# A change to a kernel

A Trainium2 kernel in raw Bass. Each change is traced through the code before it is run; then its result is given, and at the end why.

## The inputs

From the reference program:

~~~python
D_MODEL = 2048
BATCH = 1
SEQ = 512
DEPTH = 1
D_RNN = 2048
RNN_BLOCKS = 16
RNN_BLOCK = D_RNN // RNN_BLOCKS
RNN_CONV = 4
LRU_C = 8.0
D_CONV = 2048
CONF_WIDTH = 31
MEM_LEN = 256
XA_HEADS = 4
XA_HEAD_DIM = D_MODEL // XA_HEADS
N_KEYS = 128
N_EXPERTS = N_KEYS * N_KEYS
PEER_HEADS = 8
PEER_KEY_DIM = 128
PEER_HALF = PEER_KEY_DIM // 2
PEER_TOPK = 16
PEER_HK = PEER_HEADS * PEER_TOPK
PEER_TOKEN_BLOCK = 128
DN_ALPHA = (2 * DEPTH) ** 0.25
DN_BETA = (8 * DEPTH) ** -0.25
LN_EPS = 1e-5
IN_WIDTH = 2 * D_RNN + 2 * D_CONV + 2 * D_MODEL
IN_SPLITS = (D_RNN, 2 * D_RNN, 2 * D_RNN + D_CONV, 2 * D_RNN + 2 * D_CONV, 2 * D_RNN + 2 * D_CONV + D_MODEL)
kernel_name = 'hybrid_rglru_conformer_peer_deepnorm'
~~~

The reference program's inputs, by name, type and shape:

~~~text
x: float32 [1, 512, 2048]
mem: float32 [1, 256, 2048]
w_in: float32 [1, 2048, 12288]
b_in: float32 [1, 12288]
rnn_conv_w: float32 [1, 4, 2048]
rnn_conv_b: float32 [1, 2048]
rnn_w_a: float32 [1, 16, 128, 128]
rnn_b_a: float32 [1, 2048]
rnn_w_x: float32 [1, 16, 128, 128]
rnn_b_x: float32 [1, 2048]
rnn_lambda: float32 [1, 2048]
w_rnn_out: float32 [1, 2048, 2048]
conf_dw_w: float32 [1, 31, 2048]
conf_dw_b: float32 [1, 2048]
conf_ln_g: float32 [1, 2048]
conf_ln_b: float32 [1, 2048]
w_conf_out: float32 [1, 2048, 2048]
b_conf_out: float32 [1, 2048]
w_mix_out: float32 [1, 2048, 2048]
ln1_g: float32 [1, 2048]
ln1_b: float32 [1, 2048]
xa_w_q: float32 [1, 2048, 2048]
xa_w_k: float32 [1, 2048, 2048]
xa_w_v: float32 [1, 2048, 2048]
xa_w_o: float32 [1, 2048, 2048]
ln2_g: float32 [1, 2048]
ln2_b: float32 [1, 2048]
peer_w_q: float32 [1, 2048, 1024]
peer_sub_keys: float32 [1, 2, 128, 64]
peer_u: float32 [1, 16384, 2048]
peer_v: float32 [1, 16384, 2048]
ln3_g: float32 [1, 2048]
ln3_b: float32 [1, 2048]
~~~

## The kernel

This version passes the check below. Parts that the changes do not touch are left out, as marked.

~~~python
from contextlib import ExitStack
import concourse.bass as bass
from concourse import mybir
F32 = mybir.dt.float32
F32R = mybir.dt.float32r
U32 = mybir.dt.uint32
ACT = mybir.ActivationFunctionType
ALU = mybir.AluOpType
AX_X = mybir.AxisListType.X
P = 128
D = 2048
T = 512
KC = D // P
HALF = KC // 2
WH = HALF * P
M = 256
RNN_K, CONF_K = 4, 31
HEADS, HD = 4, 512
HC = HD // P
PH, NK, TOPK, PKH = 8, 128, 16, 64
HK = PH * TOPK
N_EXPERTS = NK * NK
TT = T // P
GT = 64
# ... lines 25 to 27 left out
EG = N_EXPERTS // D
ECH = N_EXPERTS // P
# ... lines 30 to 39 left out
BASE = {}
_at = 0
for _name, _n in STAGE_CHUNKS:
    BASE[_name] = 2 * _at
    _at += _n
HALVES = 2 * _at
AHEAD_LOAD, AHEAD_SPLIT = 4, 2
class Steps:
    def __init__(self, sem, names):
        self.sem, self.names, self.at = sem, names.split(), 0
    def one(self, name):
        assert self.names[self.at % len(self.names)] == name, (name, self.names[self.at % len(self.names)])
        self.at += 1
        return 1
    def now(self, name, i=0):
        return i * len(self.names) + (len(self.names) + self.names.index(name) + 1)
    def before(self, name, i=0):
        return i * len(self.names) + (self.names.index(name) + 1)
    def all(self, n):
        return (n + 1) * len(self.names)
def build(nc, wstream, x_t, mem_t, vecs, gates_w, ident_d, keys_t, out):
    top = ExitStack()
    with top:
        def sb(name, shape, dt=F32, ctx=top):
            return ctx.enter_context(nc.sbuf_tensor(name, shape, dt))
        def sem(name, ctx=top):
            return ctx.enter_context(nc.semaphore(name))
        psum = top.enter_context(nc.psum_tensor("psum", [P, 8, 512], F32))
        vec = sb("vec", [P, NCOLS])
        hb_in = sb("hb_in", [P, 6 * KC])
        hb_ax = sb("hb_ax", [P, 2 * KC])
        nsp = sb("nsp", [P, KC])
        hcw = sb("hcw", [P, CONF_K * KC])
# ... lines 73 to 76 left out
        zero = sb("zero", [P, 1])
        kv_d = nc.dram_tensor("kv_scratch", (2 * KC, P, M), F32).ap()
        conf_d = nc.dram_tensor("conf_scratch", (KC, P, T), F32).ap()
        act_d = nc.dram_tensor("expert_act_scratch", (ECH, P, T), F32).ap()
        gate_d = nc.dram_tensor("gate_scratch", (T // GT, P, ECH, GT), F32).ap()
        loaded = [sem(f"weights_loaded{i}") for i in range(4)]
        hi_made = sem("weights_hi_made")
        split = sem("weights_split")
        raw_free = sem("weights_raw_free")
        used = sem("weights_used")
        alone = sem("wait_passed")
        def hold(eng, s, value):
            eng.wait_ge(s, value)
            eng.sem_inc(alone, 1)
        res = sb("res", [P, KC * T])
        wctx = top.enter_context(ExitStack())
        w_raw = [sb(f"w_raw{i}", [P, WH], ctx=wctx) for i in range(2)]
        w_hi = [sb(f"w_hi{i}", [P, WH], F32R, ctx=wctx) for i in range(2)]
        w_lo = [sb(f"w_lo{i}", [P, WH], F32R, ctx=wctx) for i in range(2)]
        stream = wstream.rearrange("h p n -> h p n")
# ... lines 97 to 106 stand in the diff
            pool.wait_ge(split, g + 1)
            pool.sem_inc(raw_free, 1)
        def loads(sp, name, n_chunks):
            first, last = BASE[name] + AHEAD_LOAD, min(BASE[name] + 2 * n_chunks + AHEAD_LOAD, HALVES)
# ... lines 111 to 125 stand in the diff
                for k in range(HALF):
                    kk = half * HALF + k
                    wh, wl = (w[half][:, k * P:(k + 1) * P] for w in (w_hi, w_lo))
                    xh, xl = (a[:, kk * n:(kk + 1) * n] for a in (act_hi, act_lo))
                    pe.matmul(psum[:, bank, 0:n], wh, xh, start=(kk == 0), stop=False)
# ... lines 131 to 138 stand in the diff
            return (vec if t is None else t)[:, bass.ds(c + ((COLS[name] if t is None else 0) + k), 1)]
        a_hi = sb("a_hi", [P, KC * T], F32R, ctx=wctx)
# ... lines 141 to 148 stand in the diff
        x_lo = sb("x_lo", [P, KC * T], F32R, ctx=xctx)
        tile = [res[:, k * T:(k + 1) * T] for k in range(KC)]
        const_in, c_d, c_a, c_p = sem("const_in"), sem("c_dve"), sem("c_act"), sem("c_pool")
        mem_in = sem("mem_in")
        with nc.Block() as block:
# ... lines 154 to 165 left out
            def _(pool):
                pool.sem_inc(raw_free, 2)
                pool.memset(zero[:, :], 0.0).then_inc(c_p, 1)
                pool.memset(ones[:, :], 1.0 / D).then_inc(c_p, 1)
                pool.iota(iota_u[:, :], [[1, P]], base=0, channel_multiplier=0).then_inc(c_p, 1)
                pool.wait_ge(c_p, 3)
                for g in range(AHEAD_SPLIT):
                    split_half(pool, g, 0, g)
            @block.tensor
            def _(pe):
                pe.sem_inc(used, 2)
            @block.scalar
            def _(act):
                act.wait_ge(c_d, 1)
                act.activation(tile[8][:, 0:KC], tile[9][:, 0:KC], ACT.Exp, scale=-1.0).then_inc(c_a, 1)
                act.wait_ge(c_d, 3)
                act.activation(tile[11][:, 0:KC], tile[10][:, 0:KC], ACT.Ln).then_inc(c_a, 1)
                act.wait_ge(mem_in, 16)
                act.activation(x_hi[:, 0:KC * M], res[:, 0:KC * M], ACT.Copy).then_inc(c_a, 1)
            @block.vector
            def _(dve):
# ... lines 187 to 217 left out
                done(dve.tensor_tensor(x_lo[:, 0:KC * M], res[:, 0:KC * M], x_hi[:, 0:KC * M].bitcast(F32),
                                       ALU.subtract))
        with ExitStack() as ctx:
            kv_out = sem("kv_out", ctx)
            A = Steps(sem("kv_evacuated", ctx), "copy0 copy1")
            sent = [sem(f"kv_sent{i}", ctx) for i in range(2)]
            with nc.Block() as block:
                @block.sync
                def _(sp):
# ... lines 227 to 233 stand in the diff
                        for b in range(2):
                            pe.wait_ge(A.sem, A.before(f"copy{b}", i))
                            gemm(pe, b, x_hi, x_lo, i * 4 + (BASE["kv"] + 2 * b), M)
                @block.scalar
                def _(act):
                    act.sem_inc(A.sem, 2)
                    for b in range(2):
# ... lines 241 to 248 stand in the diff
                            act.dma_start(kv_d[bass.ds(i * 2 + b, 1)].rearrange("a p n -> (a p) n"),
                                          tile[8 + b][:, 0:M]).then_inc(sent[b], 16)
                    for b in range(2):
                        act.wait_ge(sent[b], (KC + 1) * 16)
        def split_x(read_scale, from_dram):
            with ExitStack() as ctx:
# ... lines 255 to 257 left out
                with nc.Block() as block:
                    @block.sync
                    def _(sp):
                        if from_dram:
                            sp.dma_start(res[:, :], x_t).then_inc(arrived, 16)
                    Q = KC * T // 4
                    @block.scalar
                    def _(act):
                        if from_dram:
                            act.wait_ge(arrived, 16)
                        for q in range(4):
                            act.activation(x_hi[:, q * Q:(q + 1) * Q], res[:, q * Q:(q + 1) * Q], ACT.Copy,
                                           scale=read_scale).then_inc(hi_done, 1)
                    @block.vector
                    def _(dve):
                        for q in range(4):
                            dve.wait_ge(hi_done, q + 1)
                            dve.scalar_tensor_tensor(x_lo[:, q * Q:(q + 1) * Q], res[:, q * Q:(q + 1) * Q],
                                                     read_scale, x_hi[:, q * Q:(q + 1) * Q].bitcast(F32),
# ... lines 277 to 353 stand in the diff
                s = lambda n: sem(f"{name}_{n}", ctx)
                shift = sb(f"{name}_shift", [P, T], ctx=ctx)
                y = [sb(f"{name}_y{b}", [P, T], ctx=ctx) for b in range(B if silu or turned_out is not None else 0)]
                outs = [sb(f"{name}_out{b}", [P, T], ctx=ctx)[:, :] for b in range(B if turned_out is not None else 0)]
                pe_sem, sqrt_done, st = s("pe"), s("sqrt"), s("stats")
                each = lambda *names: " ".join(f"{n}{b}" for n in names for b in range(B))
                V = Steps(s("dve"), each("scale", "shift") + (" " + each("gate") if silu else "")
                          + ("" if turned_out is not None else " " + each("lo")))
# ... lines 362 to 368 left out
                sent = [s(f"sent{b}") for b in range(B)]
                with nc.Block() as block:
# ... lines 371 to 432 left out
                    def _(dve):
# ... lines 434 to 448 left out
                        with dve.Fori(0, KC // B) as i:
# ... lines 450 to 462 left out
                            if turned_out is None:
                                for b in range(B):
                                    at = bass.ds(i * (B * T) + b * T, T)
# ... lines 466 to 471 left out
        def gated_out(name, gate_col, add_conf):
            with ExitStack() as ctx:
                th = sb(f"{name}_th", [P, T], ctx=ctx)
                yb = sb(f"{name}_y", [P, T], ctx=ctx)
                A = Steps(sem(f"{name}_act", ctx), "th y")
                V = Steps(sem(f"{name}_dve", ctx), "gate join")
                moved = sem(f"{name}_moved", ctx)
                with nc.Block() as block:
                    @block.sync
                    def _(sp):
# ... lines 482 to 488 stand in the diff
                            pe.wait_ge(A.sem, A.before("th", c))
                            gemm(pe, 0, x_hi, x_lo, c * 4 + BASE[name])
                            pe.wait_ge(A.sem, A.before("y", c))
                            gemm(pe, 1, a_hi, a_lo, c * 4 + (BASE[name] + 2))
                    @block.scalar
                    def _(act):
                        act.sem_inc(A.sem, 2)
                        if not add_conf:
                            act.sem_inc(moved, 16)
                        with act.Fori(0, KC) as c:
                            hold(act, V.sem, V.before("join", c))
# ... lines 500 to 508 stand in the diff
                            else:
                                act.activation(yb[:, :], psum[:, 1, :], ACT.Identity, bias=col("b_out", c))\
                                   .then_inc(A.sem, A.one("y"))
                                hold(act, V.sem, V.now("join", c))
                                act.dma_start(conf_d[bass.ds(c, 1)].rearrange("a p n -> (a p) n"), tile_in[:, :])\
# ... lines 514 to 523 left out
                                   .then_inc(V.sem, V.one("gate"))
                                dve.wait_ge(V.sem, V.now("gate", c))
                                dve.tensor_tensor(chunk(res, c), yb[:, :], tile_in[:, :], ALU.add)\
                                   .then_inc(V.sem, V.one("join"))
                            else:
                                dve.scalar_tensor_tensor(tile_in[:, :], th[:, :], 1.0, yb[:, :], ALU.add, ALU.mult)\
                                   .then_inc(V.sem, V.one("gate"))
                                dve.wait_ge(V.sem, V.now("gate", c))
                                dve.sem_inc(V.sem, V.one("join"))
# ... lines 533 to 554 left out
                def _(pool):
                    splits(pool, "lru", 2 * KC)
# ... lines 557 to 569 left out
                        ins.then_inc(E.sem, E.one("gates"))
# ... lines 571 to 579 left out
                        hold(act, V.sem, V.before("gate", c))
# ... lines 581 to 583 left out
                        hold(act, V.sem, V.before("lo", c))
# ... lines 585 to 595 left out
                        act.activation(chunk(a_hi, c), r, ACT.Copy).then_inc(A.sem, A.one("hi"))
# ... lines 597 to 607 left out
                        dve.wait_ge(V.sem, V.before("lo", c))
# ... lines 609 to 630 left out
                        step("gate", dve.scalar_tensor_tensor(gt, gt, 1.0, g, ALU.add, ALU.mult))
# ... lines 632 to 639 left out
                        dve.wait_ge(A.sem, A.now("hi", c))
                        after("r")
                        step("lo", dve.tensor_tensor(chunk(a_lo, c), r, chunk(a_hi, c).bitcast(F32), ALU.subtract))
# ... lines 643 to 645 left out
        def project(name, act_hi, act_lo, from_x):
            with ExitStack() as ctx:
                xr = [sb(f"{name}_x{b}", [P, T], ctx=ctx) for b in range(2)]
                V = Steps(sem(f"{name}_dve", ctx), "res0 lo0 total0 square0 res1 lo1 total1 square1")
                A = Steps(sem(f"{name}_act", ctx), "sq0 sq1")
                sq = tile_in
                x_in = [sem(f"{name}_in{b}", ctx) for b in range(2)]
                setup = sem(f"{name}_setup", ctx)
                with nc.Block() as block:
                    @block.sync
                    def _(sp):
# ... lines 657 to 663 stand in the diff
                            for b in range(2):
                                pe.wait_ge(V.sem, V.before(f"res{b}", i))
                                gemm(pe, b, act_hi, act_lo, i * 4 + (BASE[name] + 2 * b))
                    @block.scalar
                    def _(act):
                        act.sem_inc(A.sem, 2)
                        with act.Fori(0, KC // 2) as i:
                            for b in range(2):
                                if from_x:
                                    hold(act, V.sem, V.before(f"res{b}", i))
# ... lines 674 to 679 stand in the diff
                                   .then_inc(A.sem, A.one(f"sq{b}"))
                    @block.vector
                    def _(dve):
                        dve.sem_inc(V.sem, len(V.names))
                        dve.memset(total[:, :], 0.0).then_inc(setup, 1)
                        dve.memset(total2[:, :], 0.0).then_inc(setup, 1)
                        dve.wait_ge(setup, 2)
                        with dve.Fori(0, KC // 2) as i:
                            for b in range(2):
                                at = bass.ds(i * (2 * T) + b * T, T)
# ... lines 690 to 736 left out
                def _(pool):
                    splits(pool, "att", KC)
# ... lines 739 to 861 left out
        with ExitStack() as ctx:
            qt = sb("expert_q", [P, PH * T], ctx=ctx)
            keys = sb("sub_keys", [P, NK], ctx=ctx)
            A = Steps(sem("pq_act", ctx), "q0 q1")
# ... lines 866 to 868 left out
            with nc.Block() as block:
                @block.sync
                def _(sp):
                    sp.dma_start(keys[:, :], keys_t).then_inc(keys_in, 16)
# ... lines 873 to 879 stand in the diff
                        for b in range(2):
                            pe.wait_ge(A.sem, A.before(f"q{b}", i))
                            gemm(pe, b, a_hi, a_lo, i * 4 + (BASE["pq"] + 2 * b))
                    pe.wait_ge(keys_in, 16)
                    pe.wait_ge(A.sem, A.all(PH // 2))
                    for t in range(TT):
                        if t:
                            pe.wait_ge(S, t)
                        for h in range(PH):
                            for j in range(2):
                                half = slice(j * PKH, (j + 1) * PKH)
                                ins = pe.matmul(psum[:, 2 + 2 * j + h // 4, (h % 4) * P:(h % 4 + 1) * P],
                                                qt[half, h * T + t * P:h * T + (t + 1) * P], keys[half, :],
                                                start=True, stop=True)
                        ins.then_inc(E, 1)
                @block.scalar
                def _(act):
# ... lines 897 to 902 stand in the diff
                @block.vector
                def _(dve):
                    for t in range(TT):
                        dve.wait_ge(E, t + 1)
                        dve.tensor_copy(scores[:, t * D:(t + 1) * D].rearrange("p (b n) -> p b n", b=4),
                                        psum[:, 2:6, :]).then_inc(S, 1)
                    dve.wait_ge(S, TT)
# ... lines 910 to 984 left out
                def _(sp):
                    loads(sp, "pick", ECH // 2)
                @block.gpsimd
                def _(pool):
                    splits(pool, "pick", ECH // 2)
                @block.tensor
                def _(pe):
                    with pe.Fori(0, UP) as i:
                        for b in range(2):
                            up.dots(pe, b, i)
                @block.scalar
                def _(act):
                    up.start_act(act)
                    with act.Fori(0, UP) as i:
                        for b in range(2):
                            up.copy(act, b, i)
                        up.tanh_and_store(act, i, 0)
                    up.finish(act, UP)
# ... lines 1003 to 1078 left out
                def _(act):
                    act.activation(sums[:, :], sums[:, :], ACT.Exp).then_inc(s_exp, 1)
                    for k in range(2):
                        act.wait_ge(s_pe, k + 1)
                        act.activation(turned[k][:, :], psum[:, 2 + k, :], ACT.Copy).then_inc(s_hi, 1)
                    act.wait_ge(s_pe, 3)
                    act.activation(turned[2][:, :].bitcast(F32R), psum[:, 4, :], ACT.Copy).then_inc(s_hi, 1)
# ... lines 1086 to 1101 left out
                def _(pe):
                    for k, v in enumerate((key1, key2, sums)):
                        if k == 2:
                            pe.wait_ge(s_dve, 4)
                        for t in range(TT):
                            ins = pe.transpose(psum[:, 2 + k, t * P:(t + 1) * P], v[:, t * P:(t + 1) * P], ident[:, :])
                        ins.then_inc(s_pe, 1)
# ... lines 1109 to 1112 left out
        with ExitStack() as ctx:
# ... lines 1114 to 1120 left out
            gate_sent = sem("gate_sent", ctx)
            with nc.Block() as block:
                @block.sync
                def _(sp):
                    loads(sp, "gates", ECH // 2)
                @block.gpsimd
                def _(pool):
                    splits(pool, "gates", ECH // 2)
                @block.tensor
                def _(pe):
                    pe.sem_inc(E.sem, 2)
                    with pe.Fori(0, UP) as i:
                        for b in range(2):
# ... lines 1134 to 1136 left out
                            for j in range(NB):
                                at = slice(j * P, (j + 1) * P)
                                bank = psum[:, 2 + 2 * b + j // 4, (j % 4) * P:(j % 4 + 1) * P]
                                pe.matmul(bank, hot2[:, at], hot1h[:, at], start=True, stop=False)
                                ins = pe.matmul(bank, hot2[:, at], hot1l[:, at], start=False, stop=True)
                            ins.then_inc(E.sem, E.one(f"spread{b}"))
                @block.scalar
                def _(act):
                    up.start_act(act)
# ... lines 1146 to 1156 stand in the diff
                                        :, bass.ds(k * (2 * NB) + (NB * b + 4 * q), 4), :]
                                    act.activation(to, psum[:, 2 + 2 * b + q, :].rearrange("p (t e) -> p t e", t=4),
                                                   ACT.Copy).then_inc(C.sem, C.one(f"c{b}{q}"))
                            up.tanh_and_store(act, i, ECH // 2)
                        hold(act, C.sem, blk * (4 * PB) + (4 * PB + 4))
                        act.dma_start(gate_d[bass.ds(blk, 1)].rearrange("a p e t -> (a p) (e t)"), stage[:, :])\
                           .then_inc(gate_sent, 16)
# ... lines 1164 to 1166 left out
                def _(dve):
# ... lines 1168 to 1172 left out
                    with dve.Fori(0, UP) as i:
                        for b in range(2):
# ... lines 1175 to 1184 left out
                            dve.tensor_tensor(v3(hot1h[:, :]), v3(hot1[:, :]), of(g_hi), ALU.mult)\
                               .then_inc(H.sem, H.one(f"hi{b}"))
                            dve.tensor_tensor(v3(hot1l[:, :]), v3(hot1[:, :]), of(g_lo), ALU.mult)\
                               .then_inc(H.sem, H.one(f"lo{b}"))
                        up.gelu(dve, i)
                    dve.wait_ge(up.V.sem, up.V.all(UP))
                    dve.wait_ge(H.sem, H.all(UP))
# ... lines 1192 to 1263 stand in the diff
                    dve.sem_inc(S.sem, 2)
                    dve.tensor_scalar(res[:, :], res[:, :], ALPHA, None, ALU.mult).then_inc(setup, 1)
                    dve.memset(total[:, :], 0.0).then_inc(setup, 1)
# ... lines 1267 to 1295 stand in the diff
            A = Steps(sem("last_act", ctx), "sq0 sq1")
            V = Steps(sem("last_dve", ctx), "total0 square0 total1 square1")
            with nc.Block() as block:
                @block.scalar
                def _(act):
                    act.sem_inc(A.sem, 2)
                    with act.Fori(0, KC // 2) as i:
                        for b in range(2):
                            hold(act, V.sem, V.before(f"square{b}", i))
                            act.activation(sq[b][:, :], res[:, bass.ds(i * (2 * T) + b * T, T)], ACT.Square)\
                               .then_inc(A.sem, A.one(f"sq{b}"))
# ... lines 1307 to 1333 left out
    xr, gr, ca, cg, g_rnn, g_conf = (w[:, i * D:(i + 1) * D] for i in range(6))
# ... lines 1335 to 1363 left out
~~~

## The check

Each version is built for the chip and then run in the instruction-level simulator with its race detector on. The run must end, and the outputs must be finite and agree with the reference within bounds. A version can fail by a data race, a semaphore race, a deadlock, NaN or inf, wrong values, a read of memory that it has not written, or a refusal by the build. The simulator fills memory that was never written with NaN and refuses most reads of bytes that still belong to an earlier tile.

## Change 1, to the kernel above

~~~diff
--- before.py
+++ after.py
@@ -97,10 +97,19 @@
         def load_half(sp, g, s):
             hold(sp, raw_free, g + 1)
             sp.dma_start(w_raw[s % 2][:, :], stream[bass.ds(g, 1)].rearrange("a p n -> (a p) n")).then_inc(loaded[s], 16)
-        def split_half(pool, g, round_, s):
-            hold(pool, loaded[s], round_ * 16 + 16)
-            hold(pool, used, g + 1)
-            pool.tensor_tensor(w_hi[s % 2][:, :], w_raw[s % 2][:, :], zero[:, :].to_broadcast([P, WH]), ALU.add).then_inc(hi_made, 1)
+        def his(act, name, i, b):
+            for s in range(2):
+                ahead = BASE[name] + AHEAD_SPLIT + 2 * b + s
+                slot = ahead % 4
+                hold(act, loaded[slot], i * 16 + (ahead // 4 * 16 + 16))
+                hold(act, used, i * 4 + (ahead + 1))
+                act.activation(w_hi[slot % 2][:, :], w_raw[slot % 2][:, :], ACT.Copy).then_inc(hi_made, 1)
+        def split_half(pool, g, round_, s, hi_by_act=False):
+            if not hi_by_act:
+                hold(pool, loaded[s], round_ * 16 + 16)
+                hold(pool, used, g + 1)
+                pool.tensor_tensor(w_hi[s % 2][:, :], w_raw[s % 2][:, :], zero[:, :].to_broadcast([P, WH]), ALU.add)\
+                    .then_inc(hi_made, 1)
             pool.wait_ge(hi_made, g + 1)
             pool.tensor_tensor(w_lo[s % 2][:, :], w_raw[s % 2][:, :], w_hi[s % 2][:, :].bitcast(F32),
                                ALU.subtract).then_inc(split, 1)
@@ -111,15 +120,17 @@
             with sp.Fori(0, (last - first) // 4) as i:
                 for s in range(4):
                     load_half(sp, i * 4 + (first + s), s)
-        def splits(pool, name, n_chunks):
+        def splits(pool, name, n_chunks, hi_by_act=False, each=None):
             first, last = BASE[name] + AHEAD_SPLIT, min(BASE[name] + 2 * n_chunks + AHEAD_SPLIT, HALVES)
             n = (last - first) // 4
             with pool.Fori(0, n) as i:
                 for s in range(4):
                     slot = (AHEAD_SPLIT + s) % 4
-                    split_half(pool, i * 4 + (first + s), i + (first + s) // 4, slot)
+                    split_half(pool, i * 4 + (first + s), i + (first + s) // 4, slot, hi_by_act)
+                if each:
+                    each(i)
             for g in range(first + 4 * n, last):
-                split_half(pool, g, g // 4, g % 4)
+                split_half(pool, g, g // 4, g % 4, hi_by_act)
         def gemm(pe, bank, act_hi, act_lo, g, n=T, done=None):
             for half in range(2):
                 pe.wait_ge(split, g + (half + 1))
@@ -131,8 +142,6 @@
                     pe.matmul(psum[:, bank, 0:n], wh, xl, start=False, stop=False)
                     last = pe.matmul(psum[:, bank, 0:n], wl, xh, start=False, stop=(kk == KC - 1))
                 last.then_inc(used, 1)
-        def gemm_done(eng, g):
-            eng.wait_ge(used, g + 4)
         def chunk(t, c, n=T):
             return t[:, bass.ts(c, n)]
         def col(name, c, k=0, t=None):
@@ -141,8 +150,8 @@
         a_lo = sb("a_lo", [P, KC * T], F32R, ctx=wctx)
         total = sb("total", [P, T], ctx=wctx)
         total2 = sb("total2", [P, T], ctx=wctx)
-        rstd = sb("rstd", [P, T], ctx=wctx)
-        tile_in = sb("tile_in", [P, T], ctx=wctx)
+        work = sb("work", [P, 2 * T], ctx=wctx)
+        tile_in, rstd = work[:, 0:T], work[:, T:2 * T]
         xctx = ExitStack()
         wctx.enter_context(xctx)
         x_hi = sb("x_hi", [P, KC * T], F32R, ctx=xctx)
@@ -227,7 +236,7 @@
                     loads(sp, "kv", 2 * KC)
                 @block.gpsimd
                 def _(pool):
-                    splits(pool, "kv", 2 * KC)
+                    splits(pool, "kv", 2 * KC, hi_by_act=True)
                 @block.tensor
                 def _(pe):
                     with pe.Fori(0, KC) as i:
@@ -241,8 +250,9 @@
                         act.sem_inc(sent[b], 16)
                     with act.Fori(0, KC) as i:
                         for b in range(2):
-                            act.wait_ge(sent[b], i * 16 + 16)
-                            gemm_done(act, i * 4 + (BASE["kv"] + 2 * b))
+                            his(act, "kv", i, b)
+                            hold(act, sent[b], i * 16 + 16)
+                            act.wait_ge(used, i * 4 + (BASE["kv"] + 2 * b + 4))
                             act.activation(tile[8 + b][:, 0:M], psum[:, b, 0:M], ACT.Copy)\
                                .then_inc(A.sem, A.one(f"copy{b}"))
                             hold(act, A.sem, A.now(f"copy{b}", i))
@@ -277,77 +287,102 @@
                                                      ALU.mult, ALU.subtract).then_inc(lo_done, 1)
                         dve.wait_ge(lo_done, 4)
         split_x(1.0, True)
-        with ExitStack() as ctx0:
-            PAD = CONF_K - 1
-            with ExitStack() as ctx:
-                th = rstd
-                cab = sb("glu_ca", [P, T], ctx=ctx)
-                xp = sb("glu_padded", [P, PAD + T], ctx=ctx)
-                odd = sb("glu_odd", [P, T], ctx=ctx)
-                A = Steps(sem("glu_act", ctx), "th ca sq")
-                V = Steps(sem("glu_dve", ctx), "glu " + " ".join(f"tap{k}" for k in range(CONF_K)) + " join total total2")
-                setup = sem("glu_setup", ctx)
-                with nc.Block() as block:
-                    @block.sync
-                    def _(sp):
-                        loads(sp, "glu", 2 * KC)
-                    @block.gpsimd
-                    def _(pool):
-                        splits(pool, "glu", 2 * KC)
-                    @block.tensor
-                    def _(pe):
-                        with pe.Fori(0, KC) as c:
-                            pe.wait_ge(A.sem, A.before("th", c))
-                            gemm(pe, 0, x_hi, x_lo, c * 4 + BASE["glu"])
-                            pe.wait_ge(A.sem, A.before("ca", c))
-                            gemm(pe, 1, x_hi, x_lo, c * 4 + (BASE["glu"] + 2))
-                    @block.scalar
-                    def _(act):
-                        act.sem_inc(A.sem, len(A.names))
-                        with act.Fori(0, KC) as c:
-                            hold(act, V.sem, V.before("glu", c))
-                            gemm_done_alone = hold(act, used, c * 4 + (BASE["glu"] + 4))
-                            act.activation(th[:, :], psum[:, 0, :], ACT.Tanh, bias=col("", c, 3 * KC, hb_in),
-                                           scale=0.5).then_inc(A.sem, A.one("th"))
-                            hold(act, used, c * 4 + (BASE["glu"] + 6))
-                            act.activation(cab[:, :], psum[:, 1, :], ACT.Identity, bias=col("b_in", c, 2 * KC))\
-                               .then_inc(A.sem, A.one("ca"))
-                            hold(act, V.sem, V.now("join", c))
-                            act.activation(tile_in[:, :], chunk(res, c), ACT.Square).then_inc(A.sem, A.one("sq"))
-                    @block.vector
-                    def _(dve):
-                        dve.sem_inc(V.sem, len(V.names))
-                        dve.memset(xp[:, 0:PAD], 0.0).then_inc(setup, 1)
-                        dve.memset(total[:, :], 0.0).then_inc(setup, 1)
-                        dve.memset(total2[:, :], 0.0).then_inc(setup, 1)
-                        dve.wait_ge(setup, 3)
-                        with dve.Fori(0, KC) as c:
-                            even = chunk(res, c)
-                            dve.wait_ge(V.sem, V.before("join", c))
-                            dve.wait_ge(A.sem, A.now("ca", c))
-                            dve.scalar_tensor_tensor(xp[:, PAD:PAD + T], th[:, :], 1.0, cab[:, :], ALU.add, ALU.mult)\
-                               .then_inc(V.sem, V.one("glu"))
-                            dve.wait_ge(V.sem, V.now("glu", c))
-                            for k in range(CONF_K):
-                                acc = odd[:, :] if k % 2 else even
-                                tap = col("", c, k * KC, hcw)
-                                if k == 0:
-                                    ins = dve.tensor_scalar(acc, xp[:, 0:T], tap, col("conf_b", c), ALU.mult, ALU.add)
-                                elif k == 1:
-                                    ins = dve.tensor_scalar(acc, xp[:, 1:1 + T], tap, None, ALU.mult)
-                                else:
-                                    dve.wait_ge(V.sem, V.now(f"tap{k - 2}", c))
-                                    ins = dve.scalar_tensor_tensor(acc, xp[:, k:k + T], tap, acc, ALU.mult, ALU.add)
-                                ins.then_inc(V.sem, V.one(f"tap{k}"))
-                            dve.wait_ge(V.sem, V.now(f"tap{CONF_K - 1}", c))
-                            dve.tensor_tensor(even, even, odd[:, :], ALU.add).then_inc(V.sem, V.one("join"))
-                            dve.wait_ge(V.sem, V.now("join", c))
-                            dve.tensor_tensor(total[:, :], total[:, :], even, ALU.add).then_inc(V.sem, V.one("total"))
-                            dve.wait_ge(A.sem, A.now("sq", c))
-                            dve.wait_ge(V.sem, V.before("total2", c))
-                            dve.tensor_tensor(total2[:, :], total2[:, :], tile_in[:, :], ALU.add)\
-                               .then_inc(V.sem, V.one("total2"))
-                        dve.wait_ge(V.sem, V.all(KC))
+        PAD = CONF_K - 1
+        with ExitStack() as ctx:
+            th = rstd
+            cab = sb("glu_ca", [P, T], ctx=ctx)
+            xp = sb("glu_padded", [P, PAD + T], ctx=ctx)
+            odd = sb("glu_odd", [P, T], ctx=ctx)
+            A = Steps(sem("glu_act", ctx), "th ca")
+            SQ = Steps(sem("glu_squared", ctx), "sq")
+            V = Steps(sem("glu_dve", ctx), "glu " + " ".join(f"tap{k}" for k in range(CONF_K)) + " join")
+            G = Steps(sem("glu_pool", ctx), "total total2")
+            setup = sem("glu_setup", ctx)
+            with nc.Block() as block:
+                @block.sync
+                def _(sp):
+                    loads(sp, "glu", 2 * KC)
+                @block.gpsimd
+                def _(pool):
+                    def totals(c):
+                        pool.wait_ge(V.sem, V.now("join", c - 1))
+                        pool.wait_ge(G.sem, G.before("total", c - 1))
+                        pool.tensor_tensor(total[:, :], total[:, :], chunk(res, c - 1), ALU.add)\
+                            .then_inc(G.sem, G.one("total"))
+                        pool.wait_ge(SQ.sem, SQ.now("sq", c - 1))
+                        pool.tensor_tensor(total2[:, :], total2[:, :], tile_in[:, :], ALU.add)\
+                            .then_inc(G.sem, G.one("total2"))
+                    pool.sem_inc(G.sem, len(G.names))
+                    pool.memset(total[:, :], 0.0).then_inc(setup, 1)
+                    pool.memset(total2[:, :], 0.0).then_inc(setup, 1)
+                    pool.wait_ge(setup, 2)
+                    first = BASE["glu"] + AHEAD_SPLIT
+                    for s in range(4):
+                        split_half(pool, first + s, (first + s) // 4, (first + s) % 4, hi_by_act=True)
+                    with pool.Fori(0, KC - 1) as c:
+                        for s in range(4):
+                            if s == 2:
+                                totals(c + 1)
+                            split_half(pool, c * 4 + (first + 4 + s), c, (first + s) % 4, hi_by_act=True)
+                    totals(KC)
+                    pool.wait_ge(G.sem, G.all(KC))
+                @block.tensor
+                def _(pe):
+                    with pe.Fori(0, KC) as c:
+                        pe.wait_ge(A.sem, A.before("th", c))
+                        gemm(pe, 0, x_hi, x_lo, c * 4 + BASE["glu"])
+                        pe.wait_ge(A.sem, A.before("ca", c))
+                        gemm(pe, 1, x_hi, x_lo, c * 4 + (BASE["glu"] + 2))
+                @block.scalar
+                def _(act):
+                    act.sem_inc(A.sem, len(A.names))
+                    act.sem_inc(SQ.sem, 1)
+                    def square(c):
+                        hold(act, V.sem, V.now("join", c))
+                        hold(act, G.sem, G.before("total2", c))
+                        act.activation(tile_in[:, :], chunk(res, c), ACT.Square).then_inc(SQ.sem, SQ.one("sq"))
+                    def body(c, first):
+                        his(act, "glu", c, 0)
+                        hold(act, V.sem, V.before("glu", c))
+                        hold(act, used, c * 4 + (BASE["glu"] + 4))
+                        act.activation(th, psum[:, 0, :], ACT.Tanh, bias=col("", c, 3 * KC, hb_in),
+                                       scale=0.5).then_inc(A.sem, A.one("th"))
+                        his(act, "glu", c, 1)
+                        hold(act, used, c * 4 + (BASE["glu"] + 6))
+                        act.activation(cab[:, :], psum[:, 1, :], ACT.Identity, bias=col("b_in", c, 2 * KC))\
+                           .then_inc(A.sem, A.one("ca"))
+                        if not first:
+                            square(c - 1)
+                    body(0, True)
+                    with act.Fori(0, KC - 1) as c:
+                        body(c + 1, False)
+                    square(KC - 1)
+                @block.vector
+                def _(dve):
+                    dve.sem_inc(V.sem, len(V.names))
+                    dve.memset(xp[:, 0:PAD], 0.0).then_inc(setup, 1)
+                    dve.wait_ge(setup, 3)
+                    with dve.Fori(0, KC) as c:
+                        even = chunk(res, c)
+                        dve.wait_ge(V.sem, V.before("join", c))
+                        dve.wait_ge(A.sem, A.now("ca", c))
+                        dve.scalar_tensor_tensor(xp[:, PAD:PAD + T], th, 1.0, cab[:, :], ALU.add, ALU.mult)\
+                           .then_inc(V.sem, V.one("glu"))
+                        dve.wait_ge(V.sem, V.now("glu", c))
+                        for k in range(CONF_K):
+                            acc = odd[:, :] if k % 2 else even
+                            tap = col("", c, k * KC, hcw)
+                            if k == 0:
+                                ins = dve.tensor_scalar(acc, xp[:, 0:T], tap, col("conf_b", c), ALU.mult, ALU.add)
+                            elif k == 1:
+                                ins = dve.tensor_scalar(acc, xp[:, 1:1 + T], tap, None, ALU.mult)
+                            else:
+                                dve.wait_ge(V.sem, V.now(f"tap{k - 2}", c))
+                                ins = dve.scalar_tensor_tensor(acc, xp[:, k:k + T], tap, acc, ALU.mult, ALU.add)
+                            ins.then_inc(V.sem, V.one(f"tap{k}"))
+                        dve.wait_ge(V.sem, V.now(f"tap{CONF_K - 1}", c))
+                        dve.tensor_tensor(even, even, odd[:, :], ALU.add).then_inc(V.sem, V.one("join"))
+                    dve.wait_ge(V.sem, V.all(KC))
         def layer_norm(name, g_name, b_name, silu=False, turned_out=None):
             B = 2 if silu else 4
             with ExitStack() as ctx:
@@ -482,7 +517,7 @@
                         loads(sp, name, 2 * KC)
                     @block.gpsimd
                     def _(pool):
-                        splits(pool, name, 2 * KC)
+                        splits(pool, name, 2 * KC, hi_by_act=True)
                     @block.tensor
                     def _(pe):
                         with pe.Fori(0, KC) as c:
@@ -500,9 +535,11 @@
                             if add_conf:
                                 act.dma_start(tile_in[:, :], conf_d[bass.ds(c, 1)].rearrange("a p n -> (a p) n"))\
                                    .then_inc(moved, 16)
+                            his(act, name, c, 0)
                             hold(act, used, c * 4 + (BASE[name] + 4))
                             act.activation(th[:, :], psum[:, 0, :], ACT.Tanh, bias=col("", c, gate_col * KC, hb_in),
                                            scale=0.5).then_inc(A.sem, A.one("th"))
+                            his(act, name, c, 1)
                             hold(act, used, c * 4 + (BASE[name] + 6))
                             if add_conf:
                                 act.activation(yb[:, :], psum[:, 1, :], ACT.Copy).then_inc(A.sem, A.one("y"))
@@ -657,7 +694,7 @@
                         loads(sp, name, KC)
                     @block.gpsimd
                     def _(pool):
-                        splits(pool, name, KC)
+                        splits(pool, name, KC, hi_by_act=True)
                     @block.tensor
                     def _(pe):
                         with pe.Fori(0, KC // 2) as i:
@@ -674,6 +711,7 @@
                                     act.dma_start(xr[b][:, :], x_t[:, bass.ds(i * (2 * T) + b * T, T)])\
                                        .then_inc(x_in[b], 16)
                             for b in range(2):
+                                his(act, name, i, b)
                                 hold(act, V.sem, V.now(f"lo{b}", i))
                                 hold(act, V.sem, V.now("square0", i) if b else V.before("square1", i))
                                 act.activation(sq[:, :], res[:, bass.ds(i * (2 * T) + b * T, T)], ACT.Square)\
@@ -873,7 +911,7 @@
                     loads(sp, "pq", PH)
                 @block.gpsimd
                 def _(pool):
-                    splits(pool, "pq", PH)
+                    splits(pool, "pq", PH, hi_by_act=True)
                 @block.tensor
                 def _(pe):
                     with pe.Fori(0, PH // 2) as i:
@@ -897,6 +935,7 @@
                     act.sem_inc(A.sem, 2)
                     with act.Fori(0, PH // 2) as i:
                         for b in range(2):
+                            his(act, "pq", i, b)
                             hold(act, used, i * 4 + (BASE["pq"] + 2 * b + 4))
                             act.activation(qt[:, bass.ds(i * (2 * T) + b * T, T)], psum[:, b, :], ACT.Copy)\
                                .then_inc(A.sem, A.one(f"q{b}"))
@@ -1146,11 +1185,12 @@
                     act.sem_inc(C.sem, 4)
                     act.sem_inc(gate_sent, 16)
                     with act.Fori(0, BLOCKS) as blk:
-                        hold(act, gate_sent, blk * 16 + 16)
                         with act.Fori(0, PB) as k:
                             i = blk * PB + k
                             for b in range(2):
                                 up.copy(act, b, i)
+                                if b == 0:
+                                    hold(act, gate_sent, blk * 16 + 16)
                                 hold(act, E.sem, E.now(f"spread{b}", i))
                                 for q in range(2):
                                     to = stage[:, :].rearrange("p (e t) -> p t e", t=GT)[
@@ -1192,72 +1232,112 @@
         tctx.close()
         pctx.close()
         with ExitStack() as ctx:
+            NQ = KC // 4
+            acts = [sb(f"first_acts{b}", [P, NQ * T], ctx=ctx) for b in range(4)]
+            gates = [sb(f"first_gates{b}", [P, NQ * T], ctx=ctx) for b in range(4)]
+            come = [sem(f"first_in{b}", ctx) for b in range(4)]
+            mul, hi, lo = (sem(f"first_{n}", ctx) for n in ("mul", "hi", "lo"))
+            with nc.Block() as block:
+                @block.sync
+                def _(sp):
+                    for q in range(4):
+                        sp.dma_start(acts[q][:, :].rearrange("p (a n) -> p a n", a=NQ),
+                                     act_d[q * NQ:(q + 1) * NQ].rearrange("a p n -> p a n")).then_inc(come[q], 16)
+                        sp.dma_start(gates[q][:, :].rearrange("p (k e t) -> p k e t", e=NQ, t=GT),
+                                     gate_d[:, :, q * NQ:(q + 1) * NQ, :].rearrange("k p e t -> p k e t"))\
+                          .then_inc(come[q], 16)
+                @block.scalar
+                def _(act):
+                    for q in range(4):
+                        act.wait_ge(mul, q + 1)
+                        act.activation(a_hi[:, q * NQ * T:(q + 1) * NQ * T], acts[q][:, :], ACT.Copy).then_inc(hi, 1)
+                @block.vector
+                def _(dve):
+                    def rest(q):
+                        dve.wait_ge(hi, q + 1)
+                        at = slice(q * NQ * T, (q + 1) * NQ * T)
+                        dve.tensor_tensor(a_lo[:, at], acts[q][:, :], a_hi[:, at].bitcast(F32), ALU.subtract)\
+                           .then_inc(lo, 1)
+                    for q in range(4):
+                        dve.wait_ge(come[q], 32)
+                        v = acts[q][:, :].rearrange("p (e k t) -> p e k t", e=NQ, t=GT)
+                        dve.tensor_tensor(v, v, gates[q][:, :].rearrange("p (k e t) -> p e k t", e=NQ, t=GT), ALU.mult)\
+                           .then_inc(mul, 1)
+                        if q:
+                            rest(q - 1)
+                    rest(3)
+                    dve.wait_ge(lo, 4)
+        with ExitStack() as ctx:
             b_hi = sb("b_hi", [P, KC * T], F32R, ctx=ctx)
             b_lo = sb("b_lo", [P, KC * T], F32R, ctx=ctx)
-            ah = [sb(f"down_h{b}", [P, T], ctx=ctx) for b in range(2)]
-            ag = [tile_in, rstd]
+            ah, ag = sb("down_acts", [P, 2 * T], ctx=ctx), work
             V = Steps(sem("down_prep", ctx), "mul0 mul1 lo0 lo1")
             A = Steps(sem("down_hi", ctx), "hi0 hi1")
             S = Steps(sem("down_sum", ctx), "sum0 sum1")
-            come = [sem(f"down_in{b}", ctx) for b in range(2)]
+            come = sem("down_in", ctx)
             setup = sem("down_setup", ctx)
             NP = KC // 2
             pair = [(a_hi, a_lo), (b_hi, b_lo)]
-            def groups(eng, body):
-                with eng.Fori(0, EG // 2 - 1) as gg:
-                    for parity in range(2):
-                        body(gg * 2 + parity, parity, True)
-                body(EG - 2, 0, True)
-                body(EG - 1, 1, False)
-            def fetch(sp, i, b):
-                hold(sp, V.sem, V.before(f"lo{b}", i))
-                sp.dma_start(ah[b][:, :], act_d[bass.ds(i * 2 + b, 1)].rearrange("a p n -> (a p) n")).then_inc(come[b], 16)
-                sp.dma_start(ag[b][:, :].rearrange("p (k t) -> p k t", t=GT),
-                             gate_d[:, :, bass.ds(i * 2 + b, 1), :].rearrange("k p e t -> p k (e t)"))\
-                  .then_inc(come[b], 16)
+            def groups(body):
+                def run(eng):
+                    with eng.Fori(0, EG // 2 - 1) as gg:
+                        for parity in range(2):
+                            body(eng, gg * 2 + parity, parity, True)
+                    body(eng, EG - 2, 0, True)
+                    body(eng, EG - 1, 1, False)
+                return run
             with nc.Block() as block:
                 @block.sync
                 def _(sp):
-                    with sp.Fori(0, NP) as i:
-                        for b in range(2):
-                            fetch(sp, i, b)
-                    def body(g, parity, prepare):
+                    def fetch(j):
+                        hold(sp, V.sem, V.before("lo1", j))
+                        sp.dma_start(ah[:, :].rearrange("p (b n) -> p b n", b=2),
+                                     act_d[bass.ds(j * 2 + KC, 2)].rearrange("b p n -> p b n")).then_inc(come, 16)
+                        sp.dma_start(ag[:, :].rearrange("p (k b t) -> p k b t", b=2, t=GT),
+                                     gate_d[:, :, bass.ds(j * 2 + KC, 2), :].rearrange("k p b t -> p k b t"))\
+                          .then_inc(come, 16)
+                    def body(sp, g, parity, prepare):
                         n = NP if prepare else NP - AHEAD_LOAD // 4
                         with sp.Fori(0, n) as k:
                             i = g * NP + k
+                            if prepare:
+                                fetch(i)
                             for s in range(4):
                                 load_half(sp, i * 4 + (BASE["down"] + AHEAD_LOAD + s), s)
-                                if prepare and s % 2:
-                                    fetch(sp, i + NP, s // 2)
-                    groups(sp, body)
+                    groups(body)(sp)
                 @block.gpsimd
                 def _(pool):
-                    splits(pool, "down", ECH)
+                    splits(pool, "down", ECH, hi_by_act=True)
                 @block.tensor
                 def _(pe):
-                    def body(g, parity, prepare):
-                        hold(pe, V.sem, (g * (NP * 4)) + (NP * 4 + 4))
+                    def body(pe, g, parity, prepare):
+                        hold(pe, V.sem, g * (NP * 4) + 4)
                         with pe.Fori(0, NP) as k:
                             i = g * NP + k
                             for b in range(2):
                                 pe.wait_ge(S.sem, S.before(f"sum{b}", i))
                                 gemm(pe, b, *pair[parity], i * 4 + (BASE["down"] + 2 * b))
-                    groups(pe, body)
+                    groups(body)(pe)
                 @block.scalar
                 def _(act):
                     act.sem_inc(A.sem, 2)
-                    def prep(i, k, to):
-                        for b in range(2):
-                            hold(act, V.sem, V.now(f"mul{b}", i))
-                            act.activation(to[0][:, bass.ds(k * (2 * T) + b * T, T)], ah[b][:, :], ACT.Copy)\
-                               .then_inc(A.sem, A.one(f"hi{b}"))
-                    with act.Fori(0, NP) as k:
-                        prep(k, k, pair[0])
-                    def body(g, parity, prepare):
+                    def body(act, g, parity, prepare):
+                        def one(i, k, last=False):
+                            if prepare:
+                                for b in range(2):
+                                    hold(act, V.sem, V.now(f"mul{b}", i))
+                                    act.activation(pair[1 - parity][0][:, bass.ds(k * (2 * T) + b * T, T)],
+                                                   ah[:, b * T:(b + 1) * T], ACT.Copy).then_inc(A.sem, A.one(f"hi{b}"))
+                            for b in range(1 if last else 2):
+                                his(act, "down", i, b)
                         if prepare:
                             with act.Fori(0, NP) as k:
-                                prep((g + 1) * NP + k, k, pair[1 - parity])
-                    groups(act, body)
+                                one(g * NP + k, k)
+                        else:
+                            with act.Fori(0, NP - 1) as k:
+                                one(k + g * NP, k)
+                            one(g * NP + NP - 1, NP - 1, last=True)
+                    groups(body)(act)
                 @block.vector
                 def _(dve):
                     dve.sem_inc(V.sem, 4)
@@ -1267,29 +1347,28 @@
                     dve.memset(total2[:, :], 0.0).then_inc(setup, 1)
                     dve.wait_ge(setup, 3)
                     def prep(i, k, to):
+                        dve.wait_ge(come, i * 32 + 32)
                         for b in range(2):
-                            dve.wait_ge(come[b], i * 32 + 32)
-                            dve.tensor_tensor(ah[b][:, :], ah[b][:, :], ag[b][:, :], ALU.mult)\
-                               .then_inc(V.sem, V.one(f"mul{b}"))
+                            a = ah[:, b * T:(b + 1) * T].rearrange("p (k t) -> p k t", t=GT)
+                            gate = ag[:, :].rearrange("p (k b t) -> p b k t", b=2, t=GT)[:, b]
+                            dve.tensor_tensor(a, a, gate, ALU.mult).then_inc(V.sem, V.one(f"mul{b}"))
                         for b in range(2):
                             at = bass.ds(k * (2 * T) + b * T, T)
                             dve.wait_ge(V.sem, V.now(f"mul{b}", i))
                             dve.wait_ge(A.sem, A.now(f"hi{b}", i))
-                            dve.tensor_tensor(to[1][:, at], ah[b][:, :], to[0][:, at].bitcast(F32), ALU.subtract)\
-                               .then_inc(V.sem, V.one(f"lo{b}"))
-                    with dve.Fori(0, NP) as k:
-                        prep(k, k, pair[0])
-                    def body(g, parity, prepare):
+                            dve.tensor_tensor(to[1][:, at], ah[:, b * T:(b + 1) * T], to[0][:, at].bitcast(F32),
+                                              ALU.subtract).then_inc(V.sem, V.one(f"lo{b}"))
+                    def body(dve, g, parity, prepare):
                         hold(dve, S.sem, g * (NP * 2) + 2)
                         with dve.Fori(0, NP) as k:
                             i = g * NP + k
+                            if prepare:
+                                prep(i, k, pair[1 - parity])
                             for b in range(2):
                                 r = res[:, bass.ds(k * (2 * T) + b * T, T)]
                                 dve.wait_ge(used, i * 4 + (BASE["down"] + 2 * b + 4))
                                 dve.tensor_tensor(r, r, psum[:, b, :], ALU.add).then_inc(S.sem, S.one(f"sum{b}"))
-                            if prepare:
-                                prep(i + NP, k, pair[1 - parity])
-                    groups(dve, body)
+                    groups(body)(dve)
                     dve.wait_ge(S.sem, S.all(EG * NP))
         with ExitStack() as ctx:
             sq = [sb(f"last_sq{b}", [P, T], ctx=ctx) for b in range(2)]
~~~

### Trace

1. Hunks, in order.
 - Helpers: `his` moves the `w_hi` copy to ACT; `split_half`/`splits` gain `hi_by_act`; `gemm_done` goes.
 - `work` [P, 2T] replaces `tile_in` and `rstd`, which become its halves.
 - kv: `his` on ACT, `sent` held.
 - glu: totals move from DVE to Pool; squares trail by one chunk on ACT; new semaphores `SQ` and `G`; `setup` shared.
 - gated_out, project, pq: `his` added.
 - gates: the `gate_sent` hold moves inside the inner loop.
 - New "first" block fills `a_hi`/`a_lo`; down is reworked with `ah`, `ag = work`, one `come`, and prep one group ahead.

2. Do `his` and `splits` cover the same halves? `ahead = BASE[name] + AHEAD_SPLIT + 2 * b + s` plus 4i gives BASE+2 to BASE+5 on trip 0. For kv, 16 trips give 64 halves, and `splits` covers 2·32 = 64. For project, 8 trips give 32 against 32; for pq, 4 trips give 16 against 16. For down, 64 trips give 256, and the last trip uses `range(1 if last else 2)`, so 254; `min(..., HALVES)` leaves 254 if down is the last stage, as its short load loop implies. The counts agree.

3. Is `w_lo` still protected once Pool no longer holds `used`? ACT holds `used` at g+1, then increments `hi_made`; Pool waits `hi_made` at g+1 before writing `w_lo`. PE's reads of half g-2 are therefore finished first. `loaded[slot]` for half g is awaited at (g//4 + 1)·16, which is `i * 16 + (ahead // 4 * 16 + 16)`. That closes both raw and split buffers.

4. Can `his` deadlock ACT in kv, project, gated_out or pq? `his(i,0)` needs halves BASE+4i and +1 used, meaning gemm 0 of trip i; that gemm needs the previous trip's evacuation and halves made before trip i. `his(i,1)` needs gemm 1, whose halves were made by `his(i,0)`. Loads for BASE+4i+4 and +5 need the raw buffers of +2 and +3, split by then. In project, `sq0` follows `his(i,0)`, and DVE's `res0` waits only on `used` and, with `from_x`, on `x_in`, whose load ACT issues ahead of `his(i,0)`. No cycle appears.

5. glu, trip order on Pool. Loop trip c splits two halves, then calls `totals(c + 1)`, which waits join(c) and sq(c). ACT issues sq(c) inside body(c+1), after `his(c+1,1)` and `ca`. Those need gemm 1 of c+1, whose halves came from `his(c+1,0)` and Pool's s=0,1, already done. No cycle here. Pool halves: 4 + 15·4 = 64, matching 16 bodies.

6. glu counters. `G` starts at 2; `G.before("total", i)` = 2i+1, so total(i-1) is complete. `G.before("total2", i)` = 2i+2, so ACT overwrites `tile_in` after total2(i-1). `SQ.now("sq", i)` = i+2 with start 1, so trip 0 waits 2 and trip 15 waits 17. `V` has 33 names; join of trip 0 brings it to 66, which is `V.now("join", 0)` = 33+32+1. The steady-state counts hold.

7. glu setup. Does each wait name exactly one set of increments? The Pool lines are
 `pool.memset(total[:, :], 0.0).then_inc(setup, 1)`
 `pool.memset(total2[:, :], 0.0).then_inc(setup, 1)`
 `pool.wait_ge(setup, 2)`
and on DVE `dve.memset(xp[:, 0:PAD], 0.0).then_inc(setup, 1)`, then `dve.wait_ge(setup, 3)`. In total there are three increments, two from Pool and one from DVE. DVE's 3 needs all of them and is sound. Pool's 2 can be met by either Pool's pair, or by one Pool memset plus DVE's memset of 30 columns. Nothing holds the DVE memset back until Pool's wait has passed: DVE runs only a `sem_inc` before it. So value 2 does not say that `total2` is cleared. The Trainium skill states that engines run independent instruction streams synchronised only through semaphores, so both arrival orders are allowed.

8. Does something later make the mixed wait harmless? The first Pool total waits join(0), and join(0) lies behind DVE's `setup` ≥ 3, so the data of `total` and `total2` are in fact ordered: DVE passed 3, then incremented V, then Pool read. Step 7's danger to the data is thus closed by `pool.wait_ge(V.sem, V.now("join", c - 1))`. The wait itself remains one that different increments can meet, with a DVE increment unordered against it. In the removed code all three memsets and the wait of 3 sat on DVE, so no such wait existed.

9. gates hunk. The hold at `blk * 16 + 16` now precedes the first write of `stage` in each trip, since `up.copy` is not the writer in the printed lines. It stays before every `stage` write.

10. "first" block. `acts` and `gates` take 4·8 KiB each, 64 KiB, against 64 KiB of `b_hi`/`b_lo` plus more in down, so space holds. Each `come[q]` gets 32 from two DMAs and is awaited at 32. `mul`, `hi`, `lo` order the product, copy and remainder; 4·4 chunks fill `a_hi`/`a_lo`.

11. down. `fetch(j)` waits `V.before("lo1", j)` = 4j+4, so trip 0 passes at 4 and `ah`/`ag` are free later. The last prepared trip is 55: chunks 126 and 127, inside ECH = 128. PE's hold for group g is 32g+4, all preps for that group. DVE holds S at 16g+2 before rewriting the other pair, so PE has finished group g-1. ACT's copy follows mul, hence that hold. `his(i,1)` needs gemm 1 of i, which needs sum1(i-1), issued before prep(i+1). No cycle.

12. Weighing: the arithmetic, coverage and deadlock questions close. What stands is Pool's `setup` wait of 2, where three increments from two engines compete. It is present on every schedule as an unordered increment and wait, even though `total` and `total2` come out correct. The forecast is a semaphore race in the glu block; the remaining doubt is whether the detector reports it, given the data are ordered.

Verdict before the run: it fails with a semaphore race (chance of passing: 24 in 100).

### Result

The version failed with a semaphore race.

~~~text
SemaphoreRace: Pool (I-554) waits for semaphore $125 glu_setup >= 2, which can be met by Pool (I-551) (incremented it to 1), Pool (I-552) (incremented it to 2) and also by Pool (I-551) (incremented it to 1), DVE (I-885) (incremented it to 3): on hardware the wait may pass after either.
~~~

## Trying a fix

Step 7 found it: Pool (I-554) is the wait for `glu_setup` >= 2, met by both Pool memsets (I-551, I-552) or by I-551 and DVE's `xp` memset (I-885). DVE's increment must come after Pool's two; a DVE wait for 2 before the memset supplies that.

~~~diff
--- before.py
+++ after.py
@@ -361,4 +361,5 @@
                 def _(dve):
                     dve.sem_inc(V.sem, len(V.names))
+                    dve.wait_ge(setup, 2)
                     dve.memset(xp[:, 0:PAD], 0.0).then_inc(setup, 1)
                     dve.wait_ge(setup, 3)
~~~

DVE's increment is now ordered after both Pool increments, so only I-551 and I-552 can carry `setup` to 2. The wait for 3 still counts all three. Pool's memsets wait on nothing from DVE, so no cycle arises, and no semaphore or space is added. The remaining risk is a second fault hidden by this one, mainly in the new first block or the reworked down block; the printed counts there agree. Chance of passing: 80 in 100.

The patched version passed the check.

The run confirms that the check accepts `setup` once DVE's memset follows Pool's two; the patched version was not run on a chip. For the check this cures the fault. It gives up the overlap of DVE's small memset with Pool's, and keeps the rest of the change. "DVE's increment must come after Pool's two" is too strong: a semaphore of its own for DVE's memset, or a Pool wait for all three increments, also serves by the rule. No other printed place needs mending.

## Why change 1 failed

The rule decides it: an increment that a wait did not count is safe when ordered after the wait or after the increments it counted, and DVE's was neither. Before change 1 all three memsets, and one wait for all of them, sat on DVE. By the code a chip's data would likely be unharmed (not run): an early pass only lets Pool start `split_half`, which touches neither total.

On a chip. Only the checker objects to this; by the code and the pages no harm to the result on a chip follows (not run).

The trace in hindsight. Step 7 decided it, and step 8 rightly found the data ordered through `V`. Recounted: 33 names put the first join at 66, `SQ` needs 2 to 17, glu has 4 + 15·4 = 64 halves, down has 254, and the last fetch takes chunks 126 and 127. Step 4's "DVE's `res0` waits only on `used`" rests on left-out lines, step 9 on the unseen `up.copy`, and step 2 infers that down is last. The result settles step 12's doubt: the detector reports the wait even though later waits order the data. The patched version passed with these parts untouched.

To carry over. When several engines increment one semaphore and a wait asks for less than the total, check whether an increment that the wait does not mean can stand in for one that it does. Among increments of equal size, as here, it can where it is ordered neither after the wait nor after the increments that the wait counts.
